# A change to a kernel

A Trainium2 kernel in raw Bass. Each change is traced through the code before it is run; then its result is given, and at the end why.

## The inputs

From the reference program:

~~~python
D_MODEL = 1024
BATCH = 1
SEQ = 256
DEPTH = 2
DEC_BATCH = 8
DEC_SEQ = 4
PAST_LEN = 1024
PAGE_SIZE = 128
HEAD_DIM = 64
N_HEADS = D_MODEL // HEAD_DIM
H_SB = N_HEADS // 2
H_MOBA = N_HEADS - H_SB
MOBA_BLOCK = 256
MOBA_TOPK = 3
NSA_HQ = N_HEADS
NSA_HKV = 4
NSA_GROUP = NSA_HQ // NSA_HKV
CMP_BLOCK = 32
CMP_STRIDE = 16
CMP_HIDDEN = 256
SLC_BLOCK = 64
SLC_TOPK = 16
WINDOW = 512
D_FF = ((8 * D_MODEL + 3 * 256 - 1) // (3 * 256)) * 256
ROPE_THETA = 10000.0
NORM_EPS = 1e-6
SB_QBLOCK = 128
GATHER_QBLOCK = 16
N_EVEN = (DEPTH + 1) // 2
N_ODD = DEPTH // 2
EVEN_IN = 3 * N_HEADS * HEAD_DIM
ODD_IN = NSA_HQ * HEAD_DIM + 6 * NSA_HKV * HEAD_DIM + 3 * NSA_HQ
NEG_BIG = -1e30
FORCE_SCORE = 1e9
kernel_name = 'hybrid_stickbreak_moba_nsa_step'
_drawn_inputs = setup_inputs
def setup_inputs(seed: int = 0) -> dict:
    key = jax.random.key(seed)
    ks = jax.random.split(key, 24)
    n_pages = PAST_LEN // PAGE_SIZE
    n_pool = (5 * DEC_BATCH * n_pages + 3) // 4
    win_eff = min(WINDOW, PAST_LEN)
    f32 = jnp.float32
    def nrm(k, shape, scale=1.0):
        return jax.random.normal(k, shape, f32) * scale
    def gain(k, shape):
        return 1.0 + 0.02 * jax.random.normal(k, shape, f32)
    page_table = jax.random.permutation(ks[0], n_pool)[:DEC_BATCH * n_pages].reshape(DEC_BATCH, n_pages).astype(jnp.int32)
    return {
        'x_prompt': nrm(ks[1], (BATCH, SEQ, D_MODEL)),
        'x_sample': nrm(ks[2], (DEC_BATCH, DEC_SEQ, D_MODEL)),
        'cache_kv0': nrm(ks[3], (N_EVEN, n_pool, PAGE_SIZE, 2, N_HEADS, HEAD_DIM)),
        'cache_kv1': nrm(ks[4], (N_ODD, n_pool, PAGE_SIZE, 4, NSA_HKV, HEAD_DIM)),
        'state_win': nrm(ks[5], (N_ODD, DEC_BATCH, win_eff, 2, NSA_HKV, HEAD_DIM)),
        'page_table': page_table,
        'g_mix0': gain(ks[6], (N_EVEN, D_MODEL)),
        'w_in0': nrm(ks[7], (N_EVEN, D_MODEL, EVEN_IN), D_MODEL ** -0.5),
        'g_q0': gain(ks[8], (N_EVEN, HEAD_DIM)),
        'g_k0': gain(ks[9], (N_EVEN, HEAD_DIM)),
        'w_out0': nrm(ks[10], (N_EVEN, N_HEADS * HEAD_DIM, D_MODEL), (N_HEADS * HEAD_DIM) ** -0.5),
        'g_mix1': gain(ks[11], (N_ODD, D_MODEL)),
        'w_in1': nrm(ks[12], (N_ODD, D_MODEL, ODD_IN), D_MODEL ** -0.5),
        'g_q1': gain(ks[13], (N_ODD, HEAD_DIM)),
        'g_k1': gain(ks[14], (N_ODD, 3, HEAD_DIM)),
        'cmp_pe': nrm(ks[15], (N_ODD, 2, CMP_BLOCK, HEAD_DIM), 0.1),
        'cmp_w1': nrm(ks[16], (N_ODD, 2, CMP_BLOCK * HEAD_DIM, CMP_HIDDEN), (CMP_BLOCK * HEAD_DIM) ** -0.5),
        'cmp_w2': nrm(ks[17], (N_ODD, 2, CMP_HIDDEN, HEAD_DIM), CMP_HIDDEN ** -0.5),
        'w_out1': nrm(ks[18], (N_ODD, NSA_HQ * HEAD_DIM, D_MODEL), (NSA_HQ * HEAD_DIM) ** -0.5),
        'g_ffn': gain(ks[19], (DEPTH, D_MODEL)),
        'w_gu': nrm(ks[20], (DEPTH, D_MODEL, 2 * D_FF), D_MODEL ** -0.5),
        'w_down': nrm(ks[21], (DEPTH, D_FF, D_MODEL), D_FF ** -0.5),
    }
def setup_inputs(seed=0):
    import zlib
    import numpy as np
    out = dict(_drawn_inputs(seed))
    spreads = {}
    factors = {'g_mix0': 2.722,
     'g_q0': 8.0,
     'g_k0': 5.224,
     'g_mix1': 2.819,
     'g_q1': 8.0,
     'g_k1': 4.141,
     'g_ffn': 2.985,
     'cmp_pe': 4.449}
    for name, (base, spread) in spreads.items():
        noise = np.random.default_rng([zlib.crc32(name.encode()), seed]).standard_normal(out[name].shape)
        drawn = base * np.exp(spread * noise) if base else spread * noise
        out[name] = __import__('jax').numpy.asarray(drawn.astype(out[name].dtype))
    for name, factor in factors.items():
        out[name] = (out[name] * factor).astype(out[name].dtype)
    return out
~~~

## The kernel

This version passes the check below. Parts that the changes do not touch are left out, as marked.

~~~python
from contextlib import ExitStack
import concourse.bass as bass
from concourse import mybir
import numpy as np
F32 = mybir.dt.float32
I32 = mybir.dt.int32
ALU = mybir.AluOpType
ACT = mybir.ActivationFunctionType
AX = mybir.AxisListType.X
P = 128
D = 1024
KD = D // P
TP, NB, NQ = 256, 8, 4
TS = NB * NQ
T = TP + TS
PAST, PAGE = 1024, 128
NPG = PAST // PAGE
HD, NH, NKV = 64, 16, 4
# ... lines 19 to 32 left out
WT = (P, P, TS)
# ... lines 34 to 44 left out
def constants():
# ... lines 46 to 68 left out
    for name, per in (("0", 32), ("1", 64)):
        ok, past = [], []
        for g in range(NB * per // P):
            b = g * (P // per) + q // per
            ok.append((tok // NQ == b) & (tok % NQ <= q % NQ))
            past.append((tok // NQ == b) & (tok % NQ < q % NQ))
# ... lines 75 to 87 left out
def trunk(nc, off, x_prompt, x_sample, cache_kv0, cache_kv1, state_win, page_table, w_in0, w_out0, w_in1, w_out1,
# ... lines 89 to 91 left out
    with ctx:
# ... lines 93 to 100 left out
        proj_t = sb("proj", 3 * N0)
        proj = proj_t[:].rearrange("p (t n) -> p t n", t=3)
        def w1r(k, i):
            m = 16 * k + i
            t, c = (m // 8, m % 8) if m < 24 else ((m - 24) // 4, 8 + m % 4)
            return proj[:, t, c * CH:(c + 1) * CH]
        qT = sb("qT", KD * T)[:].rearrange("p (k t) -> p k t", t=T)
        kT = sb("kT", KD * T)[:].rearrange("p (k t) -> p k t", t=T)
        x2T, sqT = qT, kT
# ... lines 110 to 124 left out
        gtsum = kT.rearrange("p k t -> p (k t)").rearrange("p (i k n) -> p i k n", i=4, k=4)
        dsum = [proj_t[:, a:a + HK * P].rearrange("p (k n) -> p k n", k=HK) for a in (4096, 4096 + HK * P, 0, HK * P)]
        tsum = [big[:, FT * T:FT * T + HK * HT], qT.rearrange("p k t -> p (k t)")[:, 0:HK * HT], pq[:, 0:HK * HT],
# ... lines 128 to 151 left out
        ps = [ctx.enter_context(nc.psum_tensor(f"ps{i}", [P, 512], F32)) for i in range(8)]
# ... lines 153 to 173 left out
        in_p, in_e, in_q = ([sem(f"{n}{i}") for i in L2] for n in ("in_done", "in_kept", "in_sample_kept"))
        q_rc, q_rs, q_d = [sem(f"qk_recip{i}") for i in L2], [sem(f"qk_rstd{i}") for i in L2], [sem(f"roped{i}") for i in L2]
        t_p, t_e = [sem(f"qk_turned{i}") for i in L2], [sem(f"qk_kept{i}") for i in L2]
# ... lines 177 to 184 left out
        r_w, r_t, r_te = [sem(f"dweights{i}") for i in L2], [sem(f"dturned{i}") for i in L2], [sem(f"dkept{i}") for i in L2]
        v_c, v_x = [sem(f"pv_chunk{i}") for i in L2], [sem(f"heads_picked{i}") for i in L2]
        v_t, v_e = [sem(f"o_turned{i}") for i in L2], [sem(f"o_kept{i}") for i in L2]
        i_m, i_e, i_w, i_p = sem("cmp_max"), sem("cmp_exp"), sem("cmp_probs"), sem("importance")
        i_r = sem("importance_read")
        c_b, c_be, c_h, c_he, c_w, c_we = (sem(n) for n in ("cmp_bias", "cmp_bias_kept", "cmp_hidden", "cmp_silu", "cmp_out", "cmp_kept"))
        p_h, p_he, p_w, p_we = (sem(n) for n in ("pcmp_hidden", "pcmp_silu", "pcmp_out", "pcmp_kept"))
        g_s, g_d, g_l, g_p = sem("gates_done"), sem("gates_stored"), sem("gates_rows"), sem("gates_prompt")
        o_p, o_e = [sem(f"out_done{i}") for i in L2], [sem(f"out_added{i}") for i in L2]
        u_p, u_g, u_u, u_a, u_e = ([sem(f"{n}{i}") for i in L2] for n in ("gu_done", "g_summed", "u_summed", "silu_done", "act_kept"))
        u_x, u_w = sem("ffn_x_summed"), sem("gu_weights_summed")
        NUX, NUW, NDW, NDX = 6, 4 * (GU_STEPS - 1), 16, 7
        c_a = sem("pe_times_w1")
        d_p, d_e = [sem(f"down_done{i}") for i in L2], [sem(f"down_added{i}") for i in L2]
# ... lines 199 to 207 stand in the diff
        w_out = [w_out0[0].rearrange("(k p) n -> p k n", p=P), w_out1[0].rearrange("(k p) n -> p k n", p=P)]
        w1_h = cmp_w1[0].rearrange("k (i p) n -> p k i n", p=P)
        plan = []
        for i, n in enumerate(IN_ORDER[0]):
            plan.append((("in", 0, n), in_p[0], 3 * (i + 1)))
        plan.insert(1, (("late",), None, 0))
        for cc in range(16):
            plan.append((("k0", cc), k_p[0], 8 * (cc + 1)))
            if cc in (2, 3):
                plan.append((("w1r", cc - 2), None, 0))
        steps, nc_steps = [], 0
        for bp in range(NB // 2):
            if bp % 2 == 0:
                steps.append(("turn", bp // 2))
            for quarter in range(4):
                steps.append(("v", bp, quarter))
                if 4 * bp + quarter >= 2:
                    for _ in range(4):
                        steps.append(("c", nc_steps))
                        nc_steps += 1
            steps.append(("pick", bp))
            if bp >= 1:
                steps.append(("back", bp - 1))
        steps += [("c", n) for n in range(nc_steps, 8 * (NB + 1))]
        steps.append(("back", 3))
        for step in steps:
            if step[0] == "v":
                plan.append((("v0", step[1], step[2]), v_c[0], 4 * step[1] + step[2] + 1))
            elif step[0] == "c" and step[1] % 8 == 0 and step[1] // 8 < NB:
                plan.append((("cmp", step[1] // 8), k_p[1], step[1] + 8))
        def ffn_plan(l):
            for n in range(2):
                plan.append((("out", l, n), o_p[l], 4 * (n + 1)))
            for n in range(FT // 2):
                plan.append((("gu", l, n), u_p[l], 2 * (n + 1)))
            for n in range(8):
                last = (1, 2)[n % 2], (1, 4)[n % 2]
                done = max(DOWN_ORDER[n // 2].index(x) for x in last) + 1
# ... lines 246 to 254 stand in the diff
            order += [("v1", 2 * g - 2), ("v1", 2 * g - 1)] if g >= 1 else []
            order += [("k1", 2 * g + 3)] if g < 3 else []
        order += [("v1", 6), ("v1", 7)]
        for kind, b in order:
            plan.append(((kind, b),) + ((k_p[2], 6 * (b + 1)) if kind == "k1" else (v_c[1], 2 * (b // 2) + 2)))
        ffn_plan(1)
        place, landed, fill = {}, {}, [0] * SLOTS
        landed_half, fill_half = {}, [0] * SLOTS
        ringed = [e for e in plan if e[2]]
        def n_dmas(name):
            return {"k0": 4, "v0": 4, "gu": 2, "cmp": NPG, "k1": NPG // 2 + 1, "v1": NPG // 2 + 1}.get(name[0], 1)
        for i, e in enumerate(ringed):
            s = i % SLOTS
# ... lines 268 to 306 left out
        def _(sp):
            n_first = off["group"][0]
            sp.dma_start(ct[:, 0:n_first], consts[:, 0:n_first]).then_inc(s_first, 16)
            for t in range(2):
                sp.dma_start(proj[:, t, 0:D], x_prompt[0, t * P:(t + 1) * P, :]).then_inc(s_x, 16)
            sp.dma_start(proj[0:TS, 2, 0:D], x_sample.rearrange("b q d -> (b q) d")).then_inc(s_x, 16)
# ... lines 313 to 321 left out
            for name, _, _ in plan:
# ... lines 323 to 326 left out
                if kind == "w1r":
                    if name[1] == 0:
                        sp.wait_ge(t_p[0], 12)
                        sp.wait_ge(s_kv, 48)
                        for t in range(3):
                            sp.dma_start(proj[:, t, 0:8 * CH].rearrange("p (i n) -> p i n", n=CH),
                                         w1_h[:, t // 2, 8 * (t % 2):8 * (t % 2) + 8, :]).then_inc(s_w1, 16)
                    else:
                        sp.wait_ge(a_pv[0], NH)
                        for t in range(2):
                            sp.dma_start(proj[:, t, 8 * CH:12 * CH].rearrange("p (i n) -> p i n", n=CH),
# ... lines 338 to 347 left out
                if kind == "in":
                    l, n = name[1:]
                    w = nin[l][n]
                    jobs = [(slot[:, 0:8 * w].rearrange("p (k n) -> p k n", k=8), w_in[l][:, :, n * 512:n * 512 + w])]
                elif kind == "out":
                    l, n = name[1:]
                    jobs = [(slot.rearrange("p (k n) -> p k n", k=8), w_out[l][:, :, n * 512:(n + 1) * 512])]
                elif kind == "gu":
# ... lines 356 to 360 left out
                elif kind == "down":
# ... lines 362 to 365 left out
                elif kind in ("k0", "v0"):
# ... lines 367 to 374 left out
                elif kind == "cmp":
                    c = cache_kv1[0].rearrange("g s (two kv) h d -> g s two (kv h d)", two=2)
                    jobs = [(slot[:, r * 512:(r + 1) * 512], (c, name[1], r, 0)) for r in range(NPG)]
                elif kind in ("k1", "v1"):
                    b, v = name[1], int(kind == "v1")
                    jobs = page_jobs1(slot, kind, b)[:NPG // 2]
                    jobs.append((slot[:, NPG * KVW:(NPG + NWB) * KVW].rearrange("p (r n) -> p r n", r=NWB),
# ... lines 382 to 385 left out
                for dst, src in jobs:
# ... lines 387 to 389 left out
                    sp.dma_start(dst, src).then_inc(s_slot[s], 16)
        @block.tensor
        def _(pe):
            mm = nc.tensor.matmul
            def turn(out, in_, rows=P):
                return nc.tensor.transpose(out, in_, C("ident", 0, rows, rows))
            pe.wait_ge(s_x, 48)
            pe.wait_ge(s_first, 32)
            for t in range(3):
                for j in range(2):
                    for i in range(4):
                        last = turn(ps[2 * t + j][:, i * P:i * P + WT[t]],
                                    proj[0:WT[t], t, (4 * j + i) * P:(4 * j + i + 1) * P], WT[t])
# ... lines 403 to 410 left out
            def mean_cols(i):
                pe.wait_ge(n_ac[i], 1)
                mm(ps[7][:, 0:T], C("mean"), sqT[:, 0, :], start=True, stop=True).then_inc(n_ps[i], 1)
            def project_in(l):
                for i, n in enumerate(IN_ORDER[l]):
                    w = nin[l][n]
                    src = take(pe, "in", l, n)[:, 0:8 * w].rearrange("p (k n) -> p k n", k=8)
                    if i >= 2:
                        pe.wait_ge(in_e[l], 3 * (i - 1))
                    b = (i % 2) * 3
                    for t in range(2):
                        for k in range(KD):
                            if i == 0 and t == 0:
# ... lines 424 to 429 stand in the diff
                                last = mm(ps[b + 2][32 * j:32 * j + 32, 0:P], xT[:, k, TP:T], src[:, k, j * P:(j + 1) * P],
                                          start=k == 0, stop=k == KD - 1)
                    else:
                        for k in range(KD):
                            last = mm(ps[b + 2][0:TS, 0:w], xT[:, k, TP:T], src[:, k, :], start=k == 0, stop=k == KD - 1)
# ... lines 435 to 456 stand in the diff
                        pe.wait_ge(a_m[0], 2 * j - 8)
                    elif j >= 1:
                        pe.wait_ge(a_g, 2 * j)
                    q = [qT[64 * e:64 * e + 64, j, :] for e in range(2)]
                    k = [kT[64 * e:64 * e + 64, j, :] for e in range(2)]
                    for e in range(2):
                        mm(ps[e][:, 0:P], q[e][:, 0:P], k[e][:, 0:P], start=True, stop=True)
                    for e in range(2):
                        mm(ps[e][:, P:3 * P], q[e][:, P:2 * P], k[e][:, 0:2 * P], start=True, stop=True).then_inc(a_s[0], 1)
                def turn_w(h):
                    pe.wait_ge(a_w[0], h + 1)
                    if h >= 2:
                        pe.wait_ge(a_te[0], h - 1)
                    for j in range(3):
                        last = turn(ps[2 + h % 2][:, j * P:(j + 1) * P], R[:, 3, (h % 2) * 384 + j * P:(h % 2) * 384 + (j + 1) * P])
                    last.then_inc(a_t[0], 1)
                def values(j):
# ... lines 474 to 478 left out
                    for e in range(2):
                        mm(o[e], proj[:, 0, v + e * HD:v + (e + 1) * HD], PTp[:, e, 0:256], start=True, stop=False)
                    for e in range(2):
                        mm(o[e][:, P:2 * P], proj[:, 1, v + e * HD:v + (e + 1) * HD], PTp[:, e, 256:384],
# ... lines 483 to 492 left out
            def decode_k0():
                pe.wait_ge(qb_d[0], 1)
                for cc in range(17):
                    if cc < 16:
                        src = take(pe, "k0", cc)
                    for pp in range(4):
                        for p in range(2 * pp, 2 * pp + 2) if cc < 16 else ():
# ... lines 500 to 502 left out
                            elif i == 0:
                                pe.wait_ge(a_oe[0], 8)
                            for bl in range(4):
                                last = turn(ps[5 + i % 3][:, bl * P:(bl + 1) * P], src[:, bl * D + p * P:bl * D + (p + 1) * P])
# ... lines 507 to 521 left out
                    if cc == 8 or cc == 16:
                        g = cc // 8 - 1
                        for p in range(8):
                            for bl in range(4):
                                last = mm(ps[4][32 * bl:32 * bl + 32, (p // 4) * 32:(p // 4) * 32 + 32], qb0[:, 4 * g + bl, p, :],
                                          kT[:, p, TP:T], start=p % 4 == 0, stop=p % 4 == 3)
                        last.then_inc(k_n[0], 1)
            def turn_o(l, i):
# ... lines 530 to 534 left out
                turn(ps[4][0:64, P:2 * P], osm[:, i % 2, :]).then_inc(v_t[l], 1)
            def turn_weights0(g):
                pe.wait_ge(r_w[0], 2 * (g + 1))
                for i in range(6):
# ... lines 539 to 542 left out
                    for c in range(c0, min(c0 + 4, 9)):
                        w = P if c < 8 else TS
                        last = turn(ps[7][0:w, (c - c0) * P:(c - c0 + 1) * P], R[:, 3 * y, c * P:c * P + w])
                    last.then_inc(r_t[0], 1)
                pe.wait_ge(r_te[0], 6 * (g + 1))
            def values0(bp, quarter):
# ... lines 549 to 551 left out
                for r in range(2):
                    c = quarter * 2 + r
                    for b2 in range(2):
                        q = 32 * (2 * (bp % 2) + b2)
                        for y in range(2):
                            lo = b2 * 64 + y * 32
                            a = (b2 * 2 + r) * D + y * 512
                            last = mm(ps[5][lo:lo + 32, :], PT0[:, y, c, q:q + 32], src[:, a:a + 512], start=c == 0, stop=False)
                if quarter == 3:
                    for b2 in range(2):
                        q = 32 * (2 * (bp % 2) + b2)
                        for y in range(2):
                            lo = b2 * 64 + y * 32
                            last = mm(ps[5][lo:lo + 32, :], PT0[0:TS, y, 8, q:q + 32],
                                      proj[0:TS, 2, 2 * D + y * 512:2 * D + (y + 1) * 512], start=False, stop=True)
# ... lines 567 to 610 left out
            def down(l, cg):
# ... lines 612 to 618 left out
                elif cg == 1:
# ... lines 620 to 652 left out
            def compress(n):
# ... lines 654 to 662 left out
                if bb < NB:
                    if i == 0:
                        cmp_src[0] = take(pe, "cmp", bb)
                    for e in range(2 if i < 4 else 0):
# ... lines 667 to 669 left out
                        for r in range(4):
                            a = (4 * e + r) * 512 + i * P
                            last = turn(ps[2 + e][:, r * P:(r + 1) * P], cmp_src[0][:, a:a + P])
                        last.then_inc(k_p[1], 1)
                if bb >= 1:
# ... lines 675 to 679 left out
                            pe.wait_ge(s_w1, 80)
                    if i % 2 == 0 and 4 * b + j >= 2:
                        pe.wait_ge(c_he, 4 * b + j - 1)
                    for o in range(8 * (i % 2), 8 * (i % 2) + 8):
                        last = mm(ps[j % 2][:, 0:NKV * NCS], w1r(j // 2, o)[:, (j % 2) * P:(j % 2 + 1) * P],
                                  KC[:, b % 2, (j // 2) * 4:(j // 2) * 4 + 4, o % 8, o // 8:o // 8 + NCS],
                                  start=o == 0, stop=o == 15)
                    if i % 2 == 1:
                        last.then_inc(c_h, 1)
                    if i == 4:
                        second_k(b)
                    if i == 0 and b >= 1:
                        second_v(b - 1)
                    if n == 8 * (NB + 1) - 1:
# ... lines 694 to 702 stand in the diff
                            last = mm(ps[PCMP_BANKS[2 * k + hf]][:, 0:NKV * NCP], src[:, o, hf * P:(hf + 1) * P],
                                      XTp[:, k * 4:k * 4 + 4, o % 8, o // 8:o // 8 + NCP], start=o == 0, stop=o == 15)
                        last.then_inc(p_h, 1)
                pe.wait_ge(t_e[1], 11)
                pe.wait_ge(p_he, 4)
                hv = hidp.rearrange("p j (h n) -> p j h n", h=NKV)
                for dh in range(2):
                    for hf in range(2):
                        mm(ps[5][dh * 64:dh * 64 + 64, 0:NKV * NCP], w2[:, 0, hf, :], hidp[:, hf, :], start=hf == 0, stop=hf == 1)
                for h in range(NKV):
                    for hf in range(2):
                        last = mm(ps[4][0:NCP, h * HD:(h + 1) * HD], hv[:, 2 + hf, h, :], w2[:, 1, hf, :],
                                  start=hf == 0, stop=hf == 1)
                last.then_inc(p_w, 1)
                pe.wait_ge(p_we, 1)
            def prompt1():
                def scores(j):
# ... lines 720 to 722 left out
                    q = [qT[64 * e:64 * e + 64, j, :] for e in range(2)]
                    for br in range(2):
                        k = [kT[64 * e:64 * e + 64, 4 * br + kv, :] for e in range(2)]
# ... lines 726 to 735 left out
                def turn_w(h):
# ... lines 737 to 740 left out
                    for br in range(2):
                        for j in range(3):
                            turn(ps[4 + br][:, j * P:(j + 1) * P], W[:, br * 384 + j * P:br * 384 + (j + 1) * P])
                    for t in range(2):
                        last = turn(ps[6][0:NCP, t * P:(t + 1) * P], W[:, 768 + t * NCP:768 + (t + 1) * NCP])
                    last.then_inc(a_t[1], 1)
                def values(j):
# ... lines 748 to 755 left out
                    for br in range(2):
                        v = NQ1 + (3 + 2 * br) * KVW + kv * HD
                        for e in range(2):
                            mm(o[e], proj[:, 0, v:v + HD], X[e][:, br * 384:br * 384 + 256], start=False, stop=False)
                        for e in range(2):
                            last = mm(o[e][:, P:2 * P], proj[:, 1, v:v + HD], X[e][:, br * 384 + 256:br * 384 + 384],
# ... lines 762 to 773 left out
            def compressed_and_new(g):
                if g >= 1:
                    pe.wait_ge(r_ps[1], g)
                for b2 in range(2):
                    b, lo = 2 * g + b2, 64 * b2
                    for kp in range(2):
                        mm(ps[3][lo:lo + 64, 0:NCS], qb1[:, b, kp, :], kc[:, b, kp, :], start=kp == 0, stop=kp == 1)
                    for br in range(2):
                        for kp in range(2):
                            last = mm(ps[3][lo:lo + 64, 64 + 32 * br:96 + 32 * br], qb1[:, b, kp, :],
                                      kT[:, 2 * br + kp, TP:T], start=kp == 0, stop=kp == 1)
                last.then_inc(k_n[1], 1)
            def turn_k1(src, b, i):
                if i >= 2:
                    kept_k1(pe, b, i - 2)
                elif b == 1 or (b >= 3 and b % 2 == 1):
                    kept_k1(pe, b - 1, i + 4)
                for r in range(4):
                    a = ((4 * (i % 2) + r) * KVW + (i // 2) * P) if i < 4 else (NPG + r) * KVW + (i - 4) * P
                    last = turn(ps[6 + i % 2][:, r * P:(r + 1) * P], src[:, a:a + P])
                last.then_inc(k_p[2], 1)
            def scores_k1(g, i):
                kept_k1(pe, 2 * g, i)
                kept_k1(pe, 2 * g + 1, i)
                kp, bank = (i // 2, i % 2) if i < 4 else (i - 4, 2)
                for b2 in range(2):
                    mm(ps[bank][64 * b2:64 * b2 + 64, :], qb1[:, 2 * g + b2, kp, :], KT[:, b2, i, :],
# ... lines 801 to 806 left out
            def turn_weights1(g):
# ... lines 808 to 810 left out
                for i in range(4):
                    if i >= 2:
                        pe.wait_ge(r_te[1], 4 * g + i - 1)
                    bank = ps[6 + i % 2]
                    if i < 3:
                        for c in range(4):
                            j = 4 * i + c
                            src = R[:, 0, j * P:(j + 1) * P] if j < 8 else R[:, 1, (j - 8) * P:(j - 7) * P]
                            last = turn(bank[:, c * P:(c + 1) * P], src)
                    else:
                        turn(bank[0:TS, 0:P], R[:, 0, PAST:PAST + TS])
                        turn(bank[0:TS, P:2 * P], R[:, 1, WIN:WIN + TS])
                        a = (g % 2) * 256 + 128
                        last = turn(bank[0:NCS, 2 * P:3 * P], R[:, 2, a:a + NCS])
                    last.then_inc(r_t[1], 1)
            def values1(g):
                pe.wait_ge(r_te[1], 4 * (g + 1))
                if g >= 1:
                    pe.wait_ge(v_x[1], g)
                src = [take(pe, "v1", 2 * g + b2) for b2 in range(2)]
                o = [ps[5][64 * b2:64 * b2 + 64, 0:KVW] for b2 in range(2)]
                for j in range(12):
                    for b2 in range(2):
                        mm(o[b2], PT1[:, j, 64 * b2:64 * b2 + 64], src[b2][:, j * KVW:(j + 1) * KVW], start=j == 0, stop=False)
                for br in range(2):
                    v = NQ1 + (3 + 2 * br) * KVW
                    for b2 in range(2):
                        mm(o[b2], PT1[0:TS, 12 + br, 64 * b2:64 * b2 + 64], proj[0:TS, 2, v:v + KVW], start=False, stop=False)
                for b2 in range(2):
                    mm(o[b2], PT1[0:NCS, 14, 64 * b2:64 * b2 + 64], vc[0:NCS, 2 * g + b2, :],
                       start=False, stop=True).then_inc(v_c[1], 1)
# ... lines 842 to 849 stand in the diff
                if step[0] == "turn":
                    turn_weights0(step[1])
                elif step[0] == "v":
                    values0(*step[1:])
                elif step[0] == "back":
                    turn_o(0, step[1])
                elif step[0] == "c":
                    compress(step[1])
            pe.wait_ge(a_oe[0], 8)
            pe.wait_ge(v_e[0], 4)
            pe.wait_ge(c_we, 2 * NB)
            project_out(0)
            ffn(0)
# ... lines 863 to 872 stand in the diff
            pe.wait_ge(qb_d[1], 1)
            compressed_and_new(0)
            for b in range(2):
                src = take(pe, "k1", b)
                for i in range(6):
                    turn_k1(src, b, i)
            importance(0)
            for g in range(4):
                if g < 3:
                    src = take(pe, "k1", 2 * g + 2)
                for i in range(6):
                    scores_k1(g, i)
                    if g < 3:
# ... lines 886 to 906 left out
            for t in range(3):
                for j in range(2):
                    for i in range(4):
                        last = turn(ps[2 * t + j][0:WT[t], i * P:(i + 1) * P], hT[:, 4 * j + i, t * P:t * P + WT[t]])
                    last.then_inc(y_t, 1)
        @block.scalar
        def _(act):
            f = nc.scalar.activation
            def copy(out, in_):
                return f(out, in_, ACT.Copy)
            for t in range(3):
                for j in range(2):
                    act.wait_ge(x_t, 2 * t + j + 1)
                    v = ps[2 * t + j][:, :].rearrange("p (i n) -> p i n", i=4)
                    copy(hT[:, 4 * j:4 * j + 4, t * P:t * P + WT[t]], v[:, :, 0:WT[t]]).then_inc(x_e, 1)
# ... lines 922 to 925 left out
            def project_in(l):
                def roots(pos):
                    h0 = 0
                    for gi, (n, _, H, _) in enumerate(ROPED[l]):
                        if IN_ORDER[l].index(n) == pos:
                            act.wait_ge(q_rc[l], gi + 1)
                            f(ss[:, 0:2, h0:h0 + H], ss[:, 0:2, h0:h0 + H], ACT.Sqrt)
                            f(ss[0:TS, 2, h0:h0 + H], ss[0:TS, 2, h0:h0 + H], ACT.Sqrt).then_inc(q_rs[l], 1)
                        h0 += H
                act.wait_ge(n_rc[2 * l], 1)
                f(rt[:, :], rt[:, :], ACT.Sqrt).then_inc(n_rs[2 * l], 1)
                act.wait_ge(n_rs[2 * l], 1)
                for i, n in enumerate(IN_ORDER[l]):
                    w = nin[l][n]
                    b = (i % 2) * 3
# ... lines 941 to 946 stand in the diff
                        if full > 2:
                            act.wait_ge(in_q[l], full - 2)
# ... lines 949 to 991 stand in the diff
                    act.wait_ge(a_s[0], h + 1)
                    if h < 8:
                        if h >= 2:
                            act.wait_ge(a_w[0], h - 1)
                        f(R[:, 0, b * 384:b * 384 + 384], ps[b][:, 0:384], ACT.Sigmoid, scale=SC)
                        f(R[:, 1, b * 384:b * 384 + 384], ps[b][:, 0:384], ACT.Sigmoid, scale=-SC).then_inc(a_g, 1)
                    else:
                        act.wait_ge(a_m[0], h - 7)
                        for t, (lo, hi) in enumerate(((0, 128), (128, 384))):
                            last = f(R[:, 1, b * 384 + lo:b * 384 + hi], R[:, 0, b * 384 + lo:b * 384 + hi], ACT.Exp,
                                     scale=SC, bias=st[:, 8 * b + 2 + t:8 * b + 3 + t], accum_out=st[:, 8 * b + 4 + t:8 * b + 5 + t])
                        last.then_inc(a_e[0], 1)
                def keep(h):
# ... lines 1005 to 1007 left out
                    copy(PTp[:, h % 2, 0:384], ps[2 + h % 2][:, 0:384]).then_inc(a_te[0], 1)
                def keep_out(h):
                    if h % 2 == 1:
                        act.wait_ge(a_pv[0], h + 1)
                        copy(oT[:, h // 2, 0:TP], ps[4 + (h // 2) % 2][:, 0:TP]).then_inc(a_oe[0], 1)
# ... lines 1013 to 1020 left out
            def keep_k0(g):
                for cc in range(9 * g, (9, 16)[g]):
                    for p in range(0, 8, 2):
# ... lines 1024 to 1027 left out
                        copy(KT[:, cc % 2, p, :], ps[5 + i % 3][:, :]).then_inc(k_a[0], 1)
# ... lines 1029 to 1041 left out
            def keep_o(l, i):
                act.wait_ge(v_t[l], i + 1)
                for b2 in range(2):
                    v = ps[4][0:64, P + 64 * b2:P + 64 * b2 + 64].rearrange("p (i e q) -> p i e q", e=2, q=NQ)
                    c = TP + (2 * i + b2) * NQ
                    for e in range(2):
                        last = copy(oT[e * 64:e * 64 + 64, :, c:c + NQ], v[:, :, e, :])
                last.then_inc(v_e[l], 1)
            def keep_p0(g):
                for i in range(6):
# ... lines 1052 to 1054 left out
                    if i % 3 < 2:
                        last = copy(PT0[:, y, c0:c0 + 4, :], v)
                    else:
                        last = copy(PT0[0:TS, y, 8, :], v[0:TS, 0, :])
# ... lines 1059 to 1067 left out
            def compress(n):
                bb, i = n // 8, n % 8
                if bb < NB and i < 4:
# ... lines 1071 to 1074 left out
                    for e in range(2):
                        for par in range(2):
                            last = copy(KC[par * 64:par * 64 + 64, bb % 2, 2 * i + e, :, 0:32], x[e * 64:e * 64 + 64, :, :, par])
# ... lines 1078 to 1085 left out
            def prompt1():
                def probs(h):
                    act.wait_ge(a_m[1], h + 1)
                    W, b = R[:, h % 3, :], 24 * (h % 3)
                    for j, (lo, hi) in enumerate(((0, 128), (128, 384), (384, 512), (512, 768), (768, 783), (783, 798))):
                        last = f(W[:, lo:hi], W[:, lo:hi], ACT.Exp, scale=SC, bias=st[:, b + 6 + j:b + 7 + j],
                                 accum_out=st[:, b + 12 + j:b + 13 + j])
                    last.then_inc(a_e[1], 1)
                def keep(h):
# ... lines 1095 to 1098 left out
                    copy(X[:, 0:384], ps[4][:, 0:384])
                    copy(X[:, 384:768], ps[5][:, 0:384])
                    copy(X[0:NCP, 768:1024], ps[6][0:NCP, 0:256]).then_inc(a_te[1], 1)
                def keep_out(h):
                    if h % 2 == 1:
                        act.wait_ge(a_pv[1], h + 1)
                        copy(oT[:, h // 2, 0:TP], ps[7][:, 0:TP]).then_inc(a_oe[1], 1)
# ... lines 1106 to 1123 left out
            def keep_k1(b):
                for i in range(0, 6, 2 - b % 2):
                    act.wait_ge(k_p[2], 6 * b + i + 1)
                    if b >= 2:
                        act.wait_ge(k_s[1], 12 * (b // 2 - 1) + 2 * i + 1 + b % 2)
                    copy(KT[:, b % 2, i, :], ps[6 + i % 2][:, :]).then_inc(k_a[2], 1)
            def keep_p1(g):
                for i in range(4):
                    act.wait_ge(r_t[1], 4 * g + i + 1)
                    v = ps[6 + i % 2][:, :].rearrange("p (c n) -> p c n", c=4)
                    if i < 3:
                        last = copy(PT1[:, 4 * i:4 * i + 4, :], v)
                    else:
                        copy(PT1[0:TS, 12:14, :], v[0:TS, 0:2, :])
                        last = copy(PT1[0:NCS, 14, :], v[0:NCS, 2, :])
# ... lines 1139 to 1145 stand in the diff
            keep_k0(1)
            for step in steps:
                if step[0] == "turn":
                    keep_p0(step[1])
                    if step[1] == 0:
                        rows0(1)
                elif step[0] == "back":
                    keep_o(0, step[1])
                elif step[0] == "c":
                    compress(step[1])
            squares(1, o_e[0])
# ... lines 1157 to 1168 stand in the diff
            keep_k1(0)
            keep_k1(1)
            exp_compressed(0)
            for g in range(4):
                if g < 3:
                    keep_k1(2 * g + 2)
                exp_rows1(g)
                if g < 3:
                    keep_k1(2 * g + 3)
                    exp_compressed(g + 1)
                keep_p1(g)
                if g >= 1:
                    keep_o(1, g - 1)
            keep_o(1, 3)
            squares(3, o_e[1])
            ffn(1)
            for t in range(3):
                for j in range(2):
# ... lines 1187 to 1189 left out
                    copy(proj[0:WT[t], t, j * 512:(j + 1) * 512], ps[2 * t + j][0:WT[t], :]).then_inc(y_e, 1)
        @block.vector
        def _(dve):
# ... lines 1193 to 1217 left out
            def norm_rope(l):
                A, B = R[:, 0, 0:512], R[:, 1, 0:512]
                h0 = 0
                for gi, (n, c, H, g) in enumerate(ROPED[l]):
                    pos = IN_ORDER[l].index(n)
                    dve.wait_ge(in_e[l], 3 * (pos + 1))
                    dve.wait_ge(in_q[l], full_chunks(l, pos))
                    for t in range(3):
                        w = WT[t]
                        X = proj[0:w, t, c:c + H * HD]
# ... lines 1228 to 1237 left out
                    for t in range(3):
                        w = WT[t]
                        X = proj[0:w, t, c:c + H * HD].rearrange("p (h d) -> p h d", h=H)
# ... lines 1241 to 1248 left out
                        tt(X, a, b, ALU.add).then_inc(q_d[l], 1)
                        dve.wait_ge(q_d[l], 3 * gi + t + 1)
# ... lines 1251 to 1349 left out
            def ffn(l):
# ... lines 1351 to 1404 left out
                def sum_act(lo, hi):
                    a = [[x[:, lo:hi, :] for x in row] for row in act]
                    t = [x[:, lo:hi, :] for x in tsum]
                    dve.wait_ge(u_e[l], (HK + hi) // 2)
                    tt(t[2], a[1][1], a[0][1], ALU.subtract).then_inc(d_x, 1)
                    tt(t[1], a[1][1], t[0], ALU.subtract).then_inc(d_x, 1)
                    dve.wait_ge(d_x, NDX * l + (3 if lo == 0 else 6))
                    tt(t[3], a[1][0], t[1], ALU.subtract).then_inc(d_x, 1)
                def sum_weights(cg, lo=0, hi=4):
# ... lines 1414 to 1416 left out
                    for n, (x, a, b, op) in tuple(enumerate(ops))[lo:hi]:
                        if cg >= 1:
                            dve.wait_ge(d_p[l], 7 * (cg - 1) + DOWN_ORDER[cg - 1].index(x) + 1)
# ... lines 1420 to 1446 left out
                for n in range(1, GU_STEPS):
                    if n + 1 < GU_STEPS:
                        sum_gu(n + 1)
                    elif n + 1 == GU_STEPS:
# ... lines 1451 to 1487 left out
            def prompt1():
# ... lines 1489 to 1505 left out
                def first(h):
# ... lines 1507 to 1514 left out
                    for x, lo, hi, step in parts:
                        last = v.reduce_max(st[:, b + lo:b + hi:step], x, AX)
                    link(last)
                    ts(st[:, b + 6:b + 12], st[:, b:b + 6], -SC, None, ALU.mult).then_inc(a_m[1], 1)
                def second(h):
# ... lines 1520 to 1523 left out
                    for x, lo, hi, step in parts:
                        last = tt(x, x, rep(st[:, b + 18 + lo:b + 18 + hi:step], 2, x.shape[2]), ALU.mult)
# ... lines 1526 to 1594 left out
            for step in steps:
                if step[0] == "pick":
                    pick(0, step[1])
                elif step[0] == "c":
# ... lines 1599 to 1621 left out
        def _(pool):
# ... lines 1623 to 1625 left out
            def spread(l):
                for i, n in enumerate(IN_ORDER[l]):
                    if nin[l][n] == 512:
                        full = full_chunks(l, i)
                        pool.wait_ge(in_e[l], 3 * (i + 1))
                        for j in range(4):
                            last = nc.gpsimd.tensor_copy(proj[0:TS, 2, n * 512 + j * P:n * 512 + (j + 1) * P],
                                                         smp[32 * j:32 * j + 32, full % 2, :])
                        last.then_inc(in_q[l], 1)
            def scale_by_gain(i, dst, ready):
                for k in range(KD):
                    pool.wait_ge(ready, k + 1)
                    nc.gpsimd.tensor_scalar(dst[:, k, :], hT[:, k, :], gc[:, i * KD + k:i * KD + k + 1], None,
# ... lines 1639 to 1646 left out
            pool.wait_ge(q_d[0], 6)
            pool.wait_ge(in_e[0], 3 * len(nin[0]))
            pool.wait_ge(in_q[0], full_chunks(0, 5))
            kv = kv0_prompt[0, 0].rearrange("(t p) two h d -> t p (two h d)", p=P)
            for t in range(2):
                pool.dma_start(kv[t], proj[:, t, D:N0]).then_inc(s_kv, 16)
            pool.dma_start(kv0_sample[0].rearrange("b q two h d -> (b q) (two h d)"), proj[0:TS, 2, D:N0]).then_inc(s_kv, 16)
            pool.wait_ge(t_e[0], 12)
            pool.wait_ge(qb_z[0], 1)
            for p in range(8):
                for e in range(2):
                    h = 2 * (p % 4) + e
                    last = nc.gpsimd.tensor_copy(qb0[e * 64:e * 64 + 64, :, p, h * NQ:(h + 1) * NQ],
                                                 qT[e * 64:e * 64 + 64, p, TP:T].rearrange("p (b q) -> p b q", q=NQ))
# ... lines 1661 to 1683 left out
            pool.wait_ge(q_d[1], 15)
            pool.wait_ge(in_e[1], 3 * len(nin[1]))
            pool.wait_ge(in_q[1], full_chunks(1, 5))
            for t in range(2):
                rows = slice(t * P, (t + 1) * P)
                pool.dma_start(kv1_prompt[0, 0, rows].rearrange("p k h d -> p (k h d)"), proj[:, t, NQ1:NQ1 + 4 * KVW]).then_inc(s_kv, 16)
                pool.dma_start(win_prompt[0, 0, rows].rearrange("p k h d -> p (k h d)"), proj[:, t, NQ1 + 4 * KVW:NQ1 + 6 * KVW]).then_inc(s_kv, 16)
            pool.dma_start(kv1_sample[0].rearrange("b q k h d -> (b q) (k h d)"), proj[0:TS, 2, NQ1:NQ1 + 4 * KVW]).then_inc(s_kv, 16)
            for b in range(NB):
                pool.dma_start(flat_win[b, WIN - NQ:WIN, :], proj[b * NQ:(b + 1) * NQ, 2, NQ1 + 4 * KVW:NQ1 + 6 * KVW]).then_inc(s_kv, 16)
# ... lines 1694 to 1701 left out
            pool.wait_ge(t_e[1], 11)
            pool.wait_ge(qb_z[1], 1)
            for h in range(NH):
                kvh = h // 4
                kp, e, s = kvh // 2, kvh % 2, h % 2
                last = nc.gpsimd.tensor_copy(qb1[e * 64:e * 64 + 64, :, kp, h * NQ:(h + 1) * NQ],
                                             qT[s * 64:s * 64 + 64, h // 2, TP:T].rearrange("p (b q) -> p b q", q=NQ))
            last.then_inc(qb_d[1], 1)
            pool.wait_ge(s_page, 16)
            for i, (name, _, _) in enumerate(ringed):
# ... lines 1712 to 1715 left out
                for dst, (c, b, pg, part) in page_jobs1(ring[:, i % SLOTS, :], *name)[NPG // 2:]:
                    pool.dma_start(dst, c[page(pool, b, pg), :, part, :].rearrange("g s n -> (g s) n")).then_inc(s_half[i % SLOTS], 16)
# ... lines 1718 to 1720 left out
            for t in range(2):
                pool.wait_ge(y_e, 2 * t + 2)
                pool.dma_start(yp[t], proj[:, t, 0:D]).then_inc(s_out, 16)
            pool.wait_ge(y_e, 6)
            pool.dma_start(y_sample.rearrange("b q d -> (b q) d"), proj[0:TS, 2, 0:D]).then_inc(s_out, 16)
# ... lines 1726 to 1731 left out
def kernel(**inputs):
# ... lines 1733 to 1744 left out
    args = [nc.dram_tensor("in_" + n, a.shape, mybir.dt.from_np(a.dtype), kind="ExternalInput").ap() for n, a in arrays.items()]
    args += [nc.dram_tensor(f"out_{i}", s, F32, kind="ExternalOutput").ap() for i, s in enumerate(_OUTS)]
    args.append(nc.dram_tensor("gate_scratch", (NB, NH, NQ, 3), F32, kind="Internal").ap())
# ... lines 1748 to 1750 left out
~~~

## The check

Each version is built for the chip and then run in the instruction-level simulator with its race detector on. The run must end, and the outputs must be finite and agree with the reference within bounds. A version can fail by a data race, a semaphore race, a deadlock, NaN or inf, wrong values, a read of memory that it has not written, or a refusal by the build. The simulator fills memory that was never written with NaN and refuses most reads of bytes that still belong to an earlier tile.

## Change 1, to the kernel above

~~~diff
--- before.py
+++ after.py
@@ -199,9 +199,16 @@
         d_w, d_x = sem("down_weights_summed"), sem("act_summed")
         ch, pch = sem("vector_chain"), sem("pool_chain")
         nin = [[min(512, n - c) for c in range(0, n, 512)] for n in (N0, N1)]
-        IN_ORDER = ([1, 3, 0, 2, 4, 5], [0, 1, 2, 3, 5, 4])
+        IN_ORDER = ([1, 3, 0, 2, 4, 5], [0, 1, 2, 3, 4, 5])
         ROPED = ([(1, 512, 8, 0), (3, 1536, 8, 1)],
                  [(0, 0, 8, 2), (1, 512, 8, 2), (2, NQ1, 4, 3), (3, NQ1 + 2 * KVW, 4, 4), (4, NQ1 + 4 * KVW, 4, 5)])
+        TURNED = ([(t, 512) for t in range(3)] + [(t, c) for t in range(3) for c in (0, 1536)] + [(t, 1024) for t in range(3)],
+                  [(t, c) for c in (0, 512) for t in range(3)] + [(0, 1024), (1, 1024)] + [(t, None) for t in range(3)])
+        TURNS = ({(3, 0): (0,), (3, 1): (1,), (3, 2): (2,), (4, 0): (3, 4), (4, 1): (5, 6), (4, 2): (7, 8),
+                  (5, 0): (9,), (5, 1): (10,), (5, 2): (11,)},
+                 {(2, 0): (0,), (2, 1): (1,), (2, 2): (2,), (3, 0): (3,), (3, 1): (4,), (3, 2): (5,), (4, 0): (6,), (4, 1): (7,)})
+        def turn_bank(l, i):
+            return ps[2 + i - 8] if l == 1 and i >= 8 else ps[6 + i % 2]
         def full_chunks(l, pos):
             return sum(nin[l][n] == 512 for n in IN_ORDER[l][:pos + 1])
         w_in = [w_in0[0].rearrange("(k p) n -> p k n", p=P), w_in1[0].rearrange("(k p) n -> p k n", p=P)]
@@ -246,9 +253,10 @@
                 plan.append((("down", l, n), d_p[l], 7 * (n // 2) + done))
         ffn_plan(0)
         for i, n in enumerate(IN_ORDER[1]):
+            if i == 5:
+                plan.append((("w1", 0), p_h, 2))
             plan.append((("in", 1, n), in_p[1], 3 * (i + 1)))
-        for k in range(2):
-            plan.append((("w1", k), p_h, 2 * (k + 1)))
+        plan.append((("w1", 1), p_h, 4))
         order = [("k1", 0), ("k1", 1)]
         for g in range(4):
             order += [("k1", 2 * g + 2)] if g < 3 else []
@@ -424,6 +432,7 @@
                                 pe.wait_ge(n_x[2 * l], k + 1)
                             last = mm(ps[b + t][:, 0:w], xT[:, k, t * P:(t + 1) * P], src[:, k, :], start=k == 0, stop=k == KD - 1)
                         last.then_inc(in_p[l], 1)
+                        turn_qk(l, TURNS[l].get((i, t), ()))
                     if w == 512:
                         for k in range(KD):
                             for j in range(4):
@@ -435,22 +444,26 @@
                     last.then_inc(in_p[l], 1)
                     if i == 0:
                         mean_rows(2 * l)
-            def turn_qk(l, lo, hi):
-                if l == 0:
-                    groups = [(t, c) for t in range(3) for c in (0, 512, 1024, 1536)]
-                else:
-                    groups = [(t, c) for t in range(3) for c in (0, 512)] + [(t, 1024) for t in range(2)] + \
-                             [(t, None) for t in range(3)]
-                for i in range(lo, hi):
-                    t, c = groups[i]
-                    if i >= 6:
-                        pe.wait_ge(t_e[l], i - 5)
+                    turn_qk(l, TURNS[l].get((i, 2), ()))
+            def turn_qk(l, which):
+                for i in which:
+                    t, c = TURNED[l][i]
+                    if l == 1 and i >= 8:
+                        pe.wait_ge(q_d[1], 13 + t)
+                    elif l == 0 and c in (0, 1024):
+                        if t < 2:
+                            pe.wait_ge(in_e[0], 3 * IN_ORDER[0].index(c // 512) + t + 1)
+                        else:
+                            pe.wait_ge(in_q[0], full_chunks(0, IN_ORDER[0].index(c // 512)))
+                    else:
+                        pe.wait_ge(q_d[l], {512: 3, 1024: 6, 1536: 3, 0: 0}[c] * (l == 1 or c == 1536) + t + 1)
+                    if 2 <= i < 8 or (l == 0 and i >= 8):
+                        pe.wait_ge(t_e[l], i - 1)
                     cols = [c + j * P for j in range(4)] if c is not None else [1536, 1664, 2048, 2176]
+                    bank = turn_bank(l, i)
                     for j, a in enumerate(cols):
-                        last = turn(ps[i % 6][:, j * P:j * P + WT[t]], proj[0:WT[t], t, a:a + P], WT[t])
+                        last = turn(bank[:, j * P:j * P + WT[t]], proj[0:WT[t], t, a:a + P], WT[t])
                     last.then_inc(t_p[l], 1)
-                if hi < 11 or l == 0:
-                    pe.wait_ge(t_e[l], hi)
             def prompt0():
                 def scores(j):
                     if j >= 5:
@@ -694,9 +707,10 @@
                         second_v(b)
             def compress_prompt():
                 for k in range(2):
-                    if k == 1:
-                        pe.wait_ge(q_d[1], 15)
-                        turn_qk(1, 8, 11)
+                    if k == 0:
+                        pe.wait_ge(t_e[1], 8)
+                    else:
+                        turn_qk(1, (8, 9, 10))
                     src = take(pe, "w1", k).rearrange("p (i n) -> p i n", i=16)
                     for hf in range(2):
                         for o in range(16):
@@ -842,8 +856,7 @@
             project_in(0)
             pe.wait_ge(in_e[0], 3 * len(nin[0]))
             pe.wait_ge(in_q[0], full_chunks(0, 5))
-            pe.wait_ge(q_d[0], 6)
-            turn_qk(0, 0, 12)
+            pe.wait_ge(t_e[0], 12)
             prompt0()
             decode_k0()
             for step in steps:
@@ -863,10 +876,6 @@
             pe.wait_ge(d_e[0], 6)
             project_in(1)
             pe.wait_ge(in_e[1], 3 * len(nin[1]))
-            pe.wait_ge(q_d[1], 6)
-            turn_qk(1, 0, 6)
-            pe.wait_ge(q_d[1], 9)
-            turn_qk(1, 6, 8)
             compress_prompt()
             prompt1()
             pe.wait_ge(a_oe[1], 8)
@@ -941,6 +950,7 @@
                     for t in range(2):
                         act.wait_ge(in_p[l], 3 * i + t + 1)
                         f(proj[:, t, n * 512:n * 512 + w], ps[b + t][:, 0:w], ACT.Copy, scale=rt[:, t:t + 1]).then_inc(in_e[l], 1)
+                        keep_qk(l, TURNS[l].get((i, t), ()))
                     act.wait_ge(in_p[l], 3 * i + 3)
                     if w == 512:
                         full = full_chunks(l, i)
@@ -949,43 +959,30 @@
                         f(smp[:, full % 2, :], ps[b + 2][:, 0:P], ACT.Copy, scale=rt[:, 2:3]).then_inc(in_e[l], 1)
                     else:
                         f(proj[0:TS, 2, n * 512:n * 512 + w], ps[b + 2][0:TS, 0:w], ACT.Copy, scale=rt[0:TS, 2:3]).then_inc(in_e[l], 1)
-                    if i >= 1:
-                        roots(i - 1)
-                if l == 1:
-                    keep_qk(1, 0, 8)
-                roots(len(nin[l]) - 1)
-            def keep_qk(l, lo, hi):
-                if l == 0:
-                    i = 0
-                    for t in range(3):
-                        for dst, j in ((qT, 0), (qT, 4), (kT, 0), (kT, 4)):
-                            act.wait_ge(t_p[0], i + 1)
-                            v = ps[i % 6][:, :].rearrange("p (j n) -> p j n", j=4)
-                            copy(dst[:, j:j + 4, t * P:t * P + WT[t]], v[:, :, 0:WT[t]]).then_inc(t_e[0], 1)
-                            i += 1
-                    return
-                for i in range(lo, hi):
-                    act.wait_ge(t_p[1], i + 1)
-                    v = ps[i % 6][:, :].rearrange("p (j n) -> p j n", j=4)
-                    if i < 6:
-                        t, j = i // 2, 4 * (i % 2)
-                        last = copy(qT[:, j:j + 4, t * P:t * P + WT[t]], v[:, :, 0:WT[t]])
+                    keep_qk(l, TURNS[l].get((i, 2), ()))
+                    roots(i)
+            def keep_qk(l, which):
+                for i in which:
+                    t, c = TURNED[l][i]
+                    act.wait_ge(t_p[l], i + 1)
+                    v = turn_bank(l, i)[:, :].rearrange("p (j n) -> p j n", j=4)
+                    if l == 0 or i < 6:
+                        dst, j = (qT, kT)[c // 1024], 4 * (c % 1024 // 512)
+                        last = copy(dst[:, j:j + 4, t * P:t * P + WT[t]], v[:, :, 0:WT[t]])
                     elif i < 8:
-                        t = i - 6
                         xd = XTp[:, :, :, t * 8:(t + 1) * 8].rearrange("p (j e) o n -> p j e o n", e=2)
                         x = v[:, :, :].rearrange("p j (n o r) -> p j o n r", o=8, r=2)
                         for e in range(2):
                             for par in range(2):
                                 last = copy(xd[par * 64:par * 64 + 64, :, e, :, :], x[e * 64:e * 64 + 64, :, :, :, par])
                     elif i < 10:
-                        t = i - 8
                         kd = kT[:, :, t * P:(t + 1) * P].rearrange("p (j e) n -> p j e n", e=2)
                         for e in range(2):
                             for dh in range(2):
                                 last = copy(kd[dh * 64:dh * 64 + 64, :, e, :], v[e * 64:e * 64 + 64, :, :])
                     else:
                         last = copy(kT[:, 0:4, TP:T], v[:, :, 0:TS])
-                    last.then_inc(t_e[1], 1)
+                    last.then_inc(t_e[l], 1)
             def prompt0():
                 def probs(h):
                     b = h % 2
@@ -1139,7 +1136,6 @@
                     last.then_inc(r_te[1], 1)
             squares(0, x_e)
             project_in(0)
-            keep_qk(0, 0, 12)
             prompt0()
             keep_k0(0)
             rows0(0)
@@ -1157,12 +1153,13 @@
             ffn(0)
             squares(2, d_e[0])
             project_in(1)
+            act.wait_ge(in_e[1], 18)
             for t in range(3):
                 last = f(gates[0:WT[t], t, :], proj[0:WT[t], t, N1 - 48:N1], ACT.Sigmoid)
             last.then_inc(g_s, 1)
             for j in range(4):
                 if j == 2:
-                    keep_qk(1, 8, 11)
+                    keep_qk(1, (8, 9, 10))
                 act.wait_ge(p_h, j + 1)
                 f(hidp[:, j, :], ps[PCMP_BANKS[j]][:, 0:NKV * NCP], ACT.Silu, bias=cb[:, j:j + 1]).then_inc(p_he, 1)
             prompt1()
~~~

### Trace

1. The hunks in order.
   - `IN_ORDER[1]` becomes 0..5. `TURNED`, `TURNS` and `turn_bank` are added: banks ps[6]/ps[7], or ps[2..4] for layer 1 with i >= 8.
   - The ring plan puts `("w1", 0)` before the last "in" entry.
   - PE `project_in` calls `turn_qk` after t=0, t=1 and the sample. `turn_qk` is rewritten with waits on `q_d`, `in_e`, `in_q`, `t_e`.
   - `compress_prompt` waits `t_e[1]` >= 8, then turns 8 to 10.
   - The main PE flow drops its `q_d` waits and turn calls. Layer 0 gains `pe.wait_ge(t_e[0], 12)`.
   - ACT `project_in` interleaves `keep_qk` and calls `roots(i)` instead of `roots(i - 1)`. `keep_qk` is rewritten.
   - ACT drops `keep_qk(0, 0, 12)`, gains `act.wait_ge(in_e[1], 18)`, and calls `keep_qk(1, (8, 9, 10))`.

2. Layer 0 indices. TURNED[0] is 0..2 = (t,512); 3..8 = (0,0),(0,1536),(1,0),(1,1536),(2,0),(2,1536); 9..11 = (t,1024). All twelve pairs appear once, and TURNS covers 0..11 in rising order at (3,0)..(5,2), so `t_p` counts match i. The keep picks `(qT, kT)[c // 1024]` and `4 * (c % 1024 // 512)`: 512 gives qT,4; 1536 gives kT,4; 0 gives qT,0; 1024 gives kT,0. These are the old destinations.

3. Does each layer 0 turn read finished proj data? Rope group 0 is column 512 with `q_d` 1..3, group 1 is 1536 with 4..6. For c=512 the wait is t+1; for 1536 it is 3+t+1. For c=0, position 2, t<2 waits `in_e` >= 7 or 8; t=2 waits `in_q` >= full_chunks(0,2) = 3. For c=1024, position 3, the values are 10, 11 and `in_q` >= 4. The sample columns are written by the pool's `spread`, whose `in_q` increment is on its last copy. That increment could only mislead if the Q7 cores ran ahead of one another, but it needs all cores done with that copy, and the old code used the same count for this handover; each `in_q` value also stands for one chunk in pool order. Reads are covered.

4. Layer 1 indices. 0..2 are (t,0) with `q_d` 1..3, 3..5 are (t,512) with 4..6, 6 and 7 are (0,1024),(1,1024) with 7 and 8, and 8..10 wait 13..15. Groups 3 and 4 supply columns 1536 and 2048, and `q_d` 13 follows all of group 3 on the one vector queue. The unroped half 1280..1535 of turns 6 and 7 was copied by ACT before the vector engine's `in_e` >= 9 wait, which `q_d` >= 7 carries over. The new keep for i<6 sends column 0 to qT,0 and 512 to qT,4. Right in every case.

5. Banks while projecting. `b = (i % 2) * 3` uses ps[0..5], so turns in ps[6] and ps[7] do not meet them. Turn i in 2..7, and i >= 8 in layer 0, waits `t_e` >= i-1, meaning turn i-2 has been kept from the same bank. Layer 0, i=3: ps[7], `t_e` >= 2, turn 1 kept. i=11: ps[7], `t_e` >= 10, turn 9 kept. The first two turns have no bank wait: could the mean still be in ps[7]? `mean_rows` is issued at chunk 0, ACT's first copy needs `n_rs`, which needs `n_rc` from the mean's consumer, and PE at chunk 2 waits `in_e` >= 3. Layer 1's first turn is at (2,0), after that wait, and after `d_e[0]` >= 6 for the down projection. The Trainium skill's bank rule, that two engines may not touch one bank and quadrant at once, is kept.

6. Turns 8..10 use ps[2], ps[3], ps[4], which is what `i % 6` gave before. Projection readers of these banks are finished by `pe.wait_ge(in_e[1], 18)`. The later use of ps[4] and ps[5] in `compress_prompt` follows `t_e[1]` >= 11. If PCMP_BANKS holds ps[6] or ps[7], `t_e[1]` >= 8 at k=0 frees them.

7. Can PE, ACT, vector and pool block in a ring? ACT after chunk 0 sits in `roots(0)` for `q_rc` 1; the vector engine needs `in_e` >= 3 and `in_q` >= 1, both reachable. `roots(1)` follows chunk 1, with group 0 finishing from `q_rs` 1. At chunk 3 PE posts `in_p` then turn 0 on `q_d` 1, already promised; ACT copies t=0 then waits `t_p` >= 1. At (4,0) PE does turns 3 and 4: `t_e` >= 2 and 3 come from ACT's chunk 3 keeps, and `q_d` 4 from `roots(1)`. At (5,0) turn 9 waits `t_e` >= 8, turn 7 kept at ACT (4,2). PE chunk 4's `in_e` >= 9 needs only chunk 2. No cycle.

8. Layer 1 in the same way: (2,0) needs `q_d` 1 from `roots(0)`; (3,0) needs 4 from `roots(1)`; (4,0) needs 7 from `roots(2)`, run at the end of ACT's chunk 2. `roots(4)` finishes after chunk 4, before ACT's chunk 5. At the end, ACT takes `p_h` 1 and 2, keeps 8..10, then takes `p_h` 3; PE emits in that order.

9. Ring order. `("w1", 0)` is entry n, in 5 is n+1, `("w1", 1)` is n+2. PE takes in 5 before `w1` 0 is consumed. Does in 5 wait for `p_h` 2? Only entry n+SLOTS waits for entry n, and with at least two slots in 5 reuses an earlier slot. The swap keeps the total, so the k1 positions the pool enumerates stay put. The slot wait code is left out.

10. Early writes into qT and kT. `x2T, sqT = qT, kT`, so the mean's squares sit in kT. The keep follows `t_p`, and PE issued `mean_rows` earlier; matmuls complete in program order. Layer 1's qT also held x2T and a `tsum`; PE read them in ffn(0), and `q_d` puts the vector engine past its ffn sums.

11. XTp is now written at ACT (4,0) and (4,1), while PE still reads xT for chunks 4 and 5. Do they share bytes? Both allocations stand in left-out lines; the printed lines show no overlap.

12. Removed waits: `q_d[0]` >= 6 is implied by turn 8 and `t_e[0]` >= 12 precedes `prompt0`. SP's `t_p[0]` >= 12 before overwriting proj still means all twelve turns. The gates read gets `in_e[1]` >= 18, covering the short chunk that is now last.

13. Weighing: each printed wait has the right count and no cycle appears. The riskiest access is the early keep into XTp, qT and kT; for qT and kT, `act.wait_ge(t_p[l], i + 1)` behind the earlier PE reads closes it, and XTp's placement is the residual doubt. The forecast is that it should pass.

Verdict before the run: it passes the check (chance of passing: 77 in 100).

### Result

The version passed the check. It also gave the right result on a Trainium2 chip.

## Why change 1 passed

A near version failed with a data race:

~~~text
RaceCondition: Single-core race (core 0)
READ(proj) without proper synchronization with prior op WRITE(proj) which is Activation instruction #440, but this READ is only synchronized with Activation instructions through #437.
Prior Instruction I-11915 : ACT Activation wait:S[in_done1]>=16 out=[dt.float32@proj_set+2560:[[9216, 128], [1, 48]]] in=[dt.float32@ps3_set:[[512, 128], [1, 48]], 0, dt.float32@rt_set:[[3, 128], [1, 1]], 0] func=ActivationFunctionType.Copy  update:S[in_kept1]++1
Current Instruction I-11920 : ACT Activation out=[dt.float32@gates_set:[[144, 128], [1, 48]]] in=[dt.float32@proj_set+2560:[[9216, 128], [1, 48]], 0, 1, 0] func=ActivationFunctionType.Sigmoid 
~~~

From that version to this one:

~~~diff
--- before.py
+++ after.py
@@ -1154,4 +1154,5 @@
             squares(2, d_e[0])
             project_in(1)
+            act.wait_ge(in_e[1], 18)
             for t in range(3):
                 last = f(gates[0:WT[t], t, :], proj[0:WT[t], t, N1 - 48:N1], ACT.Sigmoid)
~~~

The weak place is the `gates` read of `proj` after `project_in(1)`. With `IN_ORDER[1]` now ending in 4, 5, the last chunk is the 48-column chunk 5, which is in no `ROPED[1]` entry. `roots(5)` therefore waits on nothing.

Before the change, position 5 was chunk 4. `roots` waited for `q_rc[1]` at 5, and the vector engine reached that group only after `in_e[1]` >= 18, so ACT was tied to its own copies.

`act.wait_ge(in_e[1], 18)` restores this: six chunks of three increments make 18.

The near version lacks only that line. Its message names the ACT copy that waits `S[in_done1]>=16` (3*5+0+1, so chunk 5, t=0) from ps3 to `proj_set+2560`, and the Sigmoid that reads the same 48 columns. It was synchronized only through #437, against #440. Likely #437 belongs to chunk 4, the last chunk whose `in_e` the vector engine awaited before `q_rc` 5.

The rule fits the message: a later ACT instruction that reads what an earlier ACT instruction wrote needs a wait that covers the write, directly or by way of another engine, or an explicit drain. The Trainium skill's Vector page agrees in kind: it measured a ScalarE accumulator output read stale as the next op's `scale`. This pair on a chip without the line is not run.

The trace in hindsight. The forecast was right. Step 12 decided it: the gates read gets `in_e[1]` >= 18, "covering the short chunk that is now last". It did not say that `roots(5)` no longer waits, and step 13 called the early keep into XTp, qT and kT the riskiest access instead, with XTp's placement as the residual doubt.

Step 3 is false in "the old code used the same count for this handover": the old PE waited `full_chunks(0, 5)`, that is 6, before any turn, while the new waits are 3 and 4. These suffice because `spread` increments once per full chunk in `IN_ORDER` order.

Steps 9 (slot waits) and 11 (where XTp and xT lie) rested on left-out lines, and step 6 on the unprinted PCMP_BANKS. The pass settles those doubts for the simulator, and the correct chip result agrees.

To carry over. When a loop's order is changed so that a chunk without a cross-engine round trip becomes last, check which wait still ties the same engine's next read to that chunk's writes.
